# A change to a kernel

A Trainium2 kernel in raw Bass. Each change is traced through the code before it is run; then its result is given, and at the end why.

## The inputs

From the reference program:

~~~python
D_MODEL = 1024
BATCH = 1
SEQ = 256
DEPTH = 2
HEAD_DIM = 64
POOL_WIDTH = D_MODEL // 4
POOL_WINDOWS = (2, 4, 8, 16)
N_POOL_GROUPS = len(POOL_WINDOWS)
POOL_GC = POOL_WIDTH // N_POOL_GROUPS
ATTN_WIDTH = D_MODEL - POOL_WIDTH
N_ATTN_HEADS = ATTN_WIDTH // HEAD_DIM
DIL_PATTERNS = ((128, 1), (512, 4), (2048, 16))
HEADS_PER_PATTERN = N_ATTN_HEADS // len(DIL_PATTERNS)
ROT_DIM = HEAD_DIM // 4
ROPE_THETA = 500000.0
BLK = 128
D_FF = 4 * D_MODEL
PLE_DIM = 256
EPS = 1e-6
DEPTH_2 = 1
GRID_W = 64
CTX_LEN = 256
DN_HEADS = 4
DN_DK = 128
DN_DV = 128
DN_KEY = DN_HEADS * DN_DK
DN_VAL = DN_HEADS * DN_DV
DN_CONV = 3
CHUNK = 64
SC_WIDTH = 512
SC_CONV = 3
FN_GROUPS = 4
FN_GROUP_DIM = 128
FN_WIDTH = FN_GROUPS * FN_GROUP_DIM
N_BRANCH = 3
D_FF_2 = ((8 * D_MODEL // 3 + 255) // 256) * 256
IN_SIZES = (2 * DN_KEY + DN_VAL, DN_VAL, 4 * DN_HEADS, 3 * SC_WIDTH, FN_WIDTH)
N_IN = 2 * DN_KEY + DN_VAL + DN_VAL + 4 * DN_HEADS + 3 * SC_WIDTH + FN_WIDTH
def setup_inputs(seed=0):
    out = dict(first_inputs(seed))
    for name, value in second_inputs(seed + 1).items():
        if name != "x":
            out[name + "_2"] = value
    return out
def setup_inputs(seed=0):
    import zlib
    import numpy as np
    out = dict(_drawn_inputs(seed))
    spreads = {}
    factors = {'norm1': 4.89,
     'pool_scale': 5.317,
     'norm3': 200.0,
     'ctx_2': 34.408,
     'c_ctx_2': 52.512,
     'norm1_g_2': 6.743,
     'dn_onorm_g_2': 178.795,
     'b_gate_2': 8.0,
     'norm2_g_2': 64.0,
     'final_g_2': 28.112,
     'norm2': 7.203,
     'dn_a_log_2': 3.393,
     'dn_dt_bias_2': 3.375,
     'w_fn_out_2': 3.956}
    for name, (base, spread) in spreads.items():
        noise = np.random.default_rng([zlib.crc32(name.encode()), seed]).standard_normal(out[name].shape)
        drawn = base * np.exp(spread * noise) if base else spread * noise
        out[name] = jnp.asarray(drawn.astype(out[name].dtype))
    for name, factor in factors.items():
        out[name] = (out[name] * factor).astype(out[name].dtype)
    return out
~~~

## The kernel

This version passes the check below. Parts that the changes do not touch are left out, as marked.

~~~python
from contextlib import ExitStack
import numpy as np
import concourse.bass as bass
from concourse import mybir
F32 = mybir.dt.float32
F32R = mybir.dt.float32r
I32 = mybir.dt.int32
ALU = mybir.AluOpType
ACT = mybir.ActivationFunctionType
AX = mybir.AxisListType
P = 128
T = 256
TT = T // P
D = 1024
KT = D // P
DEPTH = 2
HEAD = 64
# ... lines 18 to 22 left out
FF = 4096
FF2 = 2816
DN_H = 4
GRID_W = 64
# ... lines 27 to 37 left out
CH = 2048
# ... lines 39 to 42 left out
UPS = FF // 256
# ... lines 44 to 47 left out
    at, out = 0, {}
# ... lines 49 to 68 left out
    half = ROT // 2
# ... lines 70 to 115 left out
    out, at = {}, DEPTH * LV
# ... lines 117 to 140 left out
class Banks:
    def __init__(self, full, free):
        self.full, self.free = full, free
# ... lines 144 to 146 left out
    def claim(self, pe, name, bank):
        assert name not in self.uses, name
        if self.n_use[bank] > 0:
            pe.wait_ge(self.free[bank], self.n_use[bank])
        self.uses[name] = bank
        self.fulls[name] = self.n_full[bank] + 1
        self.n_use[bank] += 1
        return bank
# ... lines 155 to 157 left out
    def bank(self, name):
        return self.uses[name]
# ... lines 160 to 162 left out
def ring(order):
    n = [0]
    def take():
        n[0] += 1
        return order[(n[0] - 1) % len(order)]
# ... lines 168 to 182 left out
CTX_LAYER = 1
# ... lines 184 to 199 left out
    for at, entry in ((0, ("mod", 2 * j)), (1, ("mod", 2 * j + 1)), (1, ("modr", j)), (2, ("modc", j))):
# ... lines 201 to 211 left out
class Stream:
    def __init__(self):
        self.chunks, self.at, self.split, self.direct = [], {}, {}, {}
    def add(self, name, src, n=CH, direct=False):
        self.at[name] = len(self.chunks)
# ... lines 217 to 219 left out
    def slot(self, name):
# ... lines 221 to 223 left out
    def piece(self, name, half):
        return (2 * self.split[name] + half) % PIECES
    def pieces(self, name, half=0):
        return 2 * self.split[name] + half + 1
# ... lines 228 to 231 left out
def two_blocks(nc, a, out):
    K, NK = const_columns()
    V, ROWS_A, NV = vec_columns()
    with ExitStack() as ctx:
        def sb(name, shape, dt=F32):
            return ctx.enter_context(nc.sbuf_tensor(name, shape, dt))
        sems = {}
        def S(name):
            if name not in sems:
                sems[name] = ctx.enter_context(nc.semaphore(name))
            return sems[name]
        kt = sb("consts_sb", [P, NK])
        vec = sb("vec_cols", [P, NV])
# ... lines 245 to 252 stand in the diff
        plo = sb("ple_lo", [P, 2, T], F32R)
        h = sb("h", [P, KT, T])
        rope_c = sb("rope_cos", [P, T])
        rope_s = sb("rope_sin", [P, T])
        state = sb("state", [P, 2, DN_H, P])
        modc = sb("mod_cols", [P, 48, 2])
        final_g = sb("final_gains", [P, 2, KT])
        gains = sb("mod_gains", [P, 3, KT])
        dn_rows = sb("dn_rows", [P, 16])
        neg_a = sb("neg_exp_a", [P, 8])
        mod_cond = sb("silu_c_cols", [P, KT, 32])
        w_ba = sb("w_ba", [P, KT + 1, 16])
        rstd_w = sb("rstd", [P, T + 4])
        rstd = rstd_w[:, 0:T]
        rstd_b = sb("rstd_b", [P, 2 * T])
        ARENA = 22400
        arena = sb("arena", [P, ARENA])
        ps = [ctx.enter_context(nc.psum_tensor(f"bank{b}", [P, 512], F32)) for b in range(8)]
        all_hi, all_lo = ([x[:, k, :] for k in range(KT)] for x in (xhi, xlo))
        in_hi = [yhi[:, k, :] for k in range(4)] + all_hi[4:]
# ... lines 273 to 289 left out
        def vcol(name, i=0):
            return vec[:, V[name] + i:V[name] + i + 1]
# ... lines 292 to 313 left out
        hi_ready, lo_ready, pieces_done = S("hi_ready"), S("lo_ready"), S("pieces_done")
        direct_done = S("direct_done")
        banks = Banks([S(f"bank_full{b}") for b in range(8)], [S(f"bank_free{b}") for b in range(8)])
# ... lines 317 to 325 left out
        def layer_src(layer):
# ... lines 327 to 334 left out
            up = [k_all(w_up, 256 * j) for j in range(UPS)]
# ... lines 336 to 356 left out
        st = Stream()
# ... lines 358 to 374 left out
        for layer in range(DEPTH):
# ... lines 376 to 389 left out
        def split_hi(act, name, halves=(0, 1)):
            n = st.width(name)
            for half in halves:
                slot = st.piece(name, half)
                if name == (0, 0) and half == 0:
                    act.wait_ge(S("first_half"), 16)
                elif name == (0, 0) or half == 0:
                    act.wait_ge(landed[st.slot(name)], st.loads(name))
                v = st.pieces(name, half) - PIECES
                if v > 0:
                    act.wait_ge(pieces_done, v)
                nc.scalar.activation(whi[:, slot, 0:n], raw[:, st.slot(name), n * half:n * (half + 1)],
                                     ACT.Copy).then_inc(hi_ready, 1)
        def split_lo(dve, name, halves=(0, 1)):
            n = st.width(name)
            for half in halves:
                slot = st.piece(name, half)
                dve.wait_ge(hi_ready, st.pieces(name, half))
                nc.vector.tensor_tensor(wlo[:, slot, 0:n], raw[:, st.slot(name), n * half:n * (half + 1)],
                                        whi[:, slot, 0:n].bitcast(F32), ALU.subtract).then_inc(lo_ready, 1)
        def ln_exp_tables():
            nc.scalar.preload_act_table_set("natural_log_exp_and_others")
        def three(pe, o, ahi, alo, bhi, blo, start, stop=False):
            nc.tensor.matmul(o, ahi, bhi, start=start, stop=False, skip_group_check=True)
            nc.tensor.matmul(o, ahi, blo, start=False, stop=False, skip_group_check=True)
            return nc.tensor.matmul(o, alo, bhi, start=False, stop=stop, skip_group_check=True)
        def tiles(x, first, n):
            return [x[:, first + i, :] for i in range(n)]
        def project(pe, name, out_tile, kts, act_hi, act_lo, wait_act=None, first=True, last=True):
            n = st.width(name)
            kp = max(kts // 2, 1)
            ms = n // kp // P
            for half in range(2):
                slot = st.piece(name, half)
                pe.wait_ge(lo_ready, st.pieces(name, half))
                for m in range(ms):
                    bank, c = out_tile(m)
                    o = ps[bank][:, c:c + T]
                    for k in range(kp):
                        f = half * kp + k
                        if wait_act and m == 0:
                            wait_act(f)
                        at = k * ms * P + m * P
                        mm = three(pe, o, whi[:, slot, at:at + P], wlo[:, slot, at:at + P],
                                   act_hi[f], act_lo[f],
# ... lines 435 to 440 stand in the diff
                pe.wait_ge(lo_ready, st.pieces(name, half))
                for n in range(2):
                    w = slice(512 * n, 512 * (n + 1))
                    for t in range(TT):
                        tok = slice(P * t, P * (t + 1))
                        mm = three(pe, ps[first_bank + 2 * n + t][:, :], hi[half][:, tok], lo[half][:, tok],
                                   whi[:, slot, w], wlo[:, slot, w], start=first and half == 0,
# ... lines 448 to 450 left out
                mm.then_inc(pieces_done, 1)
        def turn_rows(pe, use, bank, rows, c):
            b = banks.claim(pe, use, bank)
# ... lines 454 to 459 left out
        def project_whole(pe, name, bank, act):
            pe.wait_ge(landed[st.slot(name)], st.loads(name))
# ... lines 462 to 467 left out
        def project_tokens(pe, name, bank):
            for half in range(2):
                slot = st.piece(name, half)
                pe.wait_ge(lo_ready, st.pieces(name, half))
# ... lines 472 to 478 left out
                mm.then_inc(pieces_done, 1)
# ... lines 480 to 487 left out
        def pair(b):
            return ps[b][:, :].rearrange("p (m t) -> p m t", m=2)
# ... lines 490 to 537 left out
        def conv_middle(x, b, tile):
            for m in range(2):
                ins = nc.scalar.activation(x[:, tile + m, :], ps[b][:, T * m:T * (m + 1)], ACT.Identity,
                                           scale=vcol("dn_conv_w_2", 12 + tile + m))
            return ins
        def conv_sides(dve, x, b, tile, row):
# ... lines 544 to 549 left out
            for m in range(2):
                y, z = view(x[:, tile + m, :]), view(ps[b][:, T * m:T * (m + 1)])
                ins = nc.vector.scalar_tensor_tensor(y[:, :, 0:row - 1], z[:, :, 1:row],
# ... lines 553 to 556 left out
        def ba_rows_sum(b, terms):
            for i, (k, x) in enumerate(terms):
                at, w = 32 * (i % 4), w_ba_row[:, 16 * k:16 * k + 32]
                mm = nc.tensor.matmul(ps[b][at:at + 32, 0:T], w, x, start=i < 4, stop=i >= len(terms) - 4,
                                      skip_group_check=True)
# ... lines 562 to 572 left out
        def pe_lat_inputs(pe, take, columns):
            for i, (name, c) in enumerate(lat_tiles):
# ... lines 575 to 580 left out
                project(pe, ("post", i), lambda m: (b, T * m), KT, all_hi, all_lo,
                        (lambda f: pe.wait_ge(S("mt_act"), f + 1)) if i == 0 else None)
            pe_ba_turned(pe, "lat", scr[2], take)
        def pe_delta(pe, part, d_, take, fill):
            lat = part == "lat"
            told = lambda name, n: (S("dn_" + name), n + (CTX_TOLD[name] if lat else 0))
            C = lambda use: banks.claim(pe, f"{part}_{use}", take())
# ... lines 588 to 643 left out
            for lv in range(1, LEVELS):
                for n in range(TT):
                    pe.wait_ge(*told("X", 2 * (lv - 1) + n + 1))
# ... lines 647 to 671 left out
            for g in range(4):
                pe.wait_ge(*told("X", 2 * LEVELS))
# ... lines 674 to 727 left out
        def act_lat_inputs(act, copy_rows):
            split_hi(act, ("post", 1))
            copy_rows()
            for i, (name, c) in enumerate(lat_tiles):
                b = banks.bank(f"lat_{name}{c}")
                act.wait_ge(pieces_done, st.pieces(("post", i), 1))
# ... lines 734 to 741 left out
                nc.scalar.activation(pair_of, pair_of, ACT.Silu).then_inc(S("silu"), 1)
            ln_exp_tables()
        def act_delta(act, part, d_, fill, settle=None):
            lat = part == "lat"
            told = lambda name, n: (S("dn_" + name), n + (CTX_TOLD[name] if lat else 0))
            W = lambda use: banks.wait_full(act, f"{part}_{use}")
            bank = lambda use: banks.bank(f"{part}_{use}")
            free = lambda ins, b: ins.then_inc(banks.free[b], 1)
# ... lines 750 to 758 left out
            nc.scalar.activation(ba_t2, ba_t2, ACT.Ln, bias=1.0).then_inc(S("dn_ba2"), 1)
            fill("ba")
            for i in range(4 if lat else 2):
# ... lines 762 to 766 left out
                if lat and i < 2:
                    nc.scalar.activation(rs, rs, ACT.Exp, scale=-0.5, bias=lnq_col).then_inc(
# ... lines 769 to 803 left out
            def by_head(to, of, cols):
                for hh in range(DN_H):
                    ins = nc.scalar.activation(h4(to)[:, hh, :], of[:, hh, :], ACT.Copy, scale=cols[:, hh:hh + 1])
# ... lines 807 to 814 left out
            for lv in range(1, LEVELS):
# ... lines 816 to 822 left out
                for n in range(TT):
                    b = W(f"xz{lv}{n}")
                    ins = nc.scalar.activation(g_A[:, 2 + n, :], ps[b][:, :], ACT.Copy)
# ... lines 826 to 851 left out
        def dve_delta(dve, part, d_, fill):
            lat = part == "lat"
            told = lambda name, n: (S("dn_" + name), n + (CTX_TOLD[name] if lat else 0))
            W = lambda use: banks.wait_full(dve, f"{part}_{use}")
            bank = lambda use: banks.bank(f"{part}_{use}")
            free = lambda ins, b: ins.then_inc(banks.free[b], 1)
# ... lines 858 to 913 left out
            def key_products(i, g):
# ... lines 915 to 917 left out
                for hh in range(DN_H):
                    one = slice(P * hh, P * (hh + 1))
                    ins = nc.vector.scalar_tensor_tensor(g_A[:, g, one], ps[b][:, one], beta_of(g)[:, hh:hh + 1],
# ... lines 921 to 934 left out
            for i, g in enumerate(BY_CHUNK):
# ... lines 936 to 943 left out
                if lat:
# ... lines 945 to 949 left out
                    ins = nc.vector.tensor_tensor(g_dec[:, g, :], ps[b][:, :], g_dec[:, g, :], ALU.mult)
# ... lines 951 to 1073 left out
        L = Arena()
# ... lines 1075 to 1096 left out
        relu = [L(2, T) for _ in range(2)]
        relu2 = [L(2, T) for _ in range(2)]
# ... lines 1099 to 1126 left out
        D_LAT = Delta(small, sil, ktok, vtok, g_A, g_X, g_T, scr, Arena(DELTA_END)(2, 512), rstd_b[:, :])
# ... lines 1128 to 1135 left out
        gate = g_q.rearrange("p a b -> p (a b)").rearrange("p (k t) -> p k t", k=KT)
# ... lines 1137 to 1140 left out
        ff_s = [scr[0].rearrange("p (m t) -> p m t", m=2), scr[1].rearrange("p (m t) -> p m t", m=2)]
        ff_p = [D_LAT.kb[:, i, :].rearrange("p (m t) -> p m t", m=2) for i in range(2)]
        @block.tensor
        def _(pe):
# ... lines 1145 to 1152 left out
            def mod_chunk(i, take):
# ... lines 1154 to 1160 left out
                pe.wait_ge(landed[st.slot(name)], st.loads(name))
                for k in range(4):
                    mm = nc.tensor.matmul(ps[b][32 * k:32 * (k + 1), :], mod_cond[:, 4 * r + k, :],
                                          raw[:, st.slot(name), 512 * k:512 * (k + 1)], start=r == 0, stop=r == 1,
                                          skip_group_check=True)
# ... lines 1166 to 1175 left out
            take = ring(range(8))
# ... lines 1177 to 1188 left out
            for layer in range(DEPTH):
                W = lambda use: banks.wait_full(pe, (layer, use))
                low, high = ring([0, 1, 2, 3]), ring([4, 5, 6, 7] if layer else [6, 7, 4, 5])
                CL = lambda use: banks.claim(pe, (layer, use), low())
                C = lambda use: banks.claim(pe, (layer, use), high())
# ... lines 1194 to 1247 left out
                for kind, x in ATT[layer]:
# ... lines 1249 to 1256 left out
                    elif kind == "V":
# ... lines 1258 to 1261 left out
                        for i in range(2):
# ... lines 1263 to 1266 left out
                            nc.tensor.matmul(o[:, 0:T], vh[:, 0, :], pt[:, 0:T], start=True, stop=False,
                                             skip_group_check=True)
                            mm = nc.tensor.matmul(o[:, P:T], vh[:, 1, :], pt[:, T:T + P], start=False, stop=True,
                                                  skip_group_check=True)
# ... lines 1271 to 1278 left out
                    elif kind == "ctx":
                        project_whole(pe, ("ctx", x), banks.claim(pe, f"ctx_c{x}", high()), hc)
                    elif kind == "ba":
                        pe.wait_ge(S("hc_ready"), 4)
                        pe.wait_ge(S("w_ba_landed"), 16)
                        ba_rows_sum(banks.claim(pe, "ctx_ba_rows", high()), [(k, hc[:, k, :]) for k in range(KT)])
                if layer == CTX_LAYER:
# ... lines 1286 to 1290 left out
                def step():
                    s = todo.pop(0)
                    kind, j = KIND.get(s, ("out", s - 10))
                    if kind == "out":
                        b = C(f"out{j}")
# ... lines 1296 to 1304 stand in the diff
                        if j == 0:
                            for b in range(4):
                                banks.claim(pe, (layer, f"down{b}"), b)
                        wait("relu_act", j + 1, UPS)
                        project_rows(pe, (layer, s), 0, tiles(yhi, 2 * (j % 2), 2), tiles(ylo, 2 * (j % 2), 2),
                                     j == 0, j == UPS - 1, S("down_half"))
                    for kind, x in FFN_EXTRA[layer].get(s, []):
                        if kind == "mod":
                            mod_chunk(x, high)
                        elif kind == "modc":
                            mod_columns(x)
                if layer == CTX_LAYER:
                    pe_delta(pe, "ctx", D_CTX, high, filler("ctx", step))
# ... lines 1318 to 1320 left out
                for c in range(2):
                    for i in range(2):
                        banks.claim(pe, (layer, f"ple{2 * c + i}"), 4 + 2 * c + i)
                    project(pe, (layer, 46 + c), lambda m: (4 + 2 * c + m // 2, T * (m % 2)), 2, tiles(phi, 0, 2), tiles(plo, 0, 2))
# ... lines 1325 to 1334 left out
            take = ring(range(8))
            C = lambda use: banks.claim(pe, use, take())
# ... lines 1337 to 1357 left out
                project(pe, ("post", n_tiles + i), lambda m: (b, T * m), KT, all_hi, all_lo)
# ... lines 1359 to 1368 left out
            for g in range(4):
                pe.wait_ge(S("fn_u"), g // 2 + 1)
                for t in range(TT):
                    b = C(f"fch{g}{t}")
                    full(nc.tensor.matmul(ps[b][:, 0:T], fn_u[g // 2][:, g % 2, P * t:P * (t + 1)], col("dft_ch", 0, T),
                                          start=True, stop=True), b)
            for i in range(2):
                pe.wait_ge(S("o_sq"), i + 1)
                b = C(f"onorm{i}")
                full(nc.tensor.matmul(ps[b][:, :], ones, scr[i], start=True, stop=True), b)
            for c in range(2):
                pe.wait_ge(S("fn_ch"), 4 * (c + 1))
                b = C(f"fpos{c}")
                for i in range(2):
                    for t in range(TT):
                        o = ps[b][:, T * i:T * (i + 1)]
                        nc.tensor.matmul(o, fn_ch[:, t, 2 * c + i, 0:P], col("dft_cos", T * t, T),
                                         start=t == 0, stop=False, skip_group_check=True)
                        mm = nc.tensor.matmul(o, fn_ch[:, t, 2 * c + i, P:2 * P], col("dft_nsin", T * t, T),
                                              start=False, stop=t == TT - 1, skip_group_check=True)
# ... lines 1389 to 1396 stand in the diff
                    y0, y1 = C(f"y{n}{2 * i}"), C(f"y{n}{2 * i + 1}")
                    project(pe, ("post", l), lambda m: ((y0, y1)[m // 2], T * (m % 2)), 4, tiles(yhi, 0, 4), tiles(ylo, 0, 4))
                    l += 1
            def merged_input(f):
                if f == 4:
                    mod_chunk(20, take)
                    mod_chunk(21, take)
                pe.wait_ge(S("merged_act"), f + 1)
            for c in range(4):
                b = C(f"wo{c}")
                project(pe, ("post", l), lambda m: (b, T * m), KT, all_hi, all_lo, merged_input if c == 0 else None)
# ... lines 1408 to 1410 left out
            sum_tiles(C("norm2"), pre_x, "sq_tiles", 4, 2)
# ... lines 1412 to 1414 left out
            def ffn_out(j, l):
                if j == 0:
                    for b in range(4):
                        banks.claim(pe, f"ffo{b}", b)
                pe.wait_ge(S("ff_act"), j + 1)
                project_rows(pe, ("post", l), 0, tiles(yhi, 2 * (j % 2), 2), tiles(ylo, 2 * (j % 2), 2),
                             j == 0, j == nff - 1, S("ffo_half"))
# ... lines 1422 to 1430 stand in the diff
                if j:
                    ffn_out(j - 1, l)
                    l += 1
            ffn_out(nff - 1, l)
            for c in range(2):
# ... lines 1436 to 1439 left out
            sum_tiles(banks.claim(pe, "final2", 4), pre_x, "sq_tiles", 8, 2)
            for half in range(2):
                for t in range(TT):
                    c = 2 * half + t
                    pe.wait_ge(S("y_cols"), 4 * (half + 1))
                    b = C(f"y_out{c}")
# ... lines 1446 to 1449 left out
        def _(act):
            full = lambda use: banks.wait_full(act, use)
            free = lambda ins, b: ins.then_inc(banks.free[b], 1)
# ... lines 1453 to 1487 left out
            for layer in range(DEPTH):
# ... lines 1489 to 1491 left out
                done = lambda s: act.wait_ge(pieces_done, st.pieces((layer, s), 1))
# ... lines 1493 to 1524 left out
                nc.scalar.activation(phi[:, :, :], pair(b), ACT.Copy).then_inc(S("p_hi"), 1)
# ... lines 1526 to 1552 left out
                if layer == CTX_LAYER:
                    for c in range(2):
# ... lines 1555 to 1558 left out
                        for m in range(2):
                            k = 2 * c + m
                            ins = nc.scalar.activation(hc[:, k, :], ps[b][:, T * m:T * (m + 1)], ACT.Identity,
# ... lines 1562 to 1564 left out
                def values(c):
                    done(7 + c)
                    b = bank(f"v{c}")
                    for t in range(TT):
                        ins = nc.scalar.activation(v_t[:, t, 256 * c:256 * (c + 1)], ps[b][:, T * t:T * (t + 1)],
# ... lines 1570 to 1600 left out
                for kind, x in ATT[layer]:
# ... lines 1602 to 1608 left out
                    elif kind == "V":
                        b = W(f"pv{x}")
                        nc.scalar.activation(xhi[:, 2 + x, :], ps[b][:, 0:T], ACT.Copy).then_inc(S("cat_hi"), 1)
                    elif kind == "pool":
                        b = W("pool")
                        for i in range(2):
                            at = layer * LV + 24 + i
                            ins = nc.scalar.activation(xhi[:, i, :], ps[b][:, T * i:T * (i + 1)], ACT.Copy,
                                                       scale=vec[:, at:at + 1])
                        ins.then_inc(S("cat_hi"), 1)
# ... lines 1619 to 1625 left out
                if layer == CTX_LAYER:
                    act.wait_ge(S("conv"), 4)
                    kv = D_CTX.sil[:, 4:12, :]
                    nc.scalar.activation(kv, kv, ACT.Silu).then_inc(S("silu"), 1)
                    ln_exp_tables()
                todo = list(range(10, 46))
                def step():
                    s = todo.pop(0)
                    kind, j = KIND.get(s, ("out", s - 10))
                    if kind == "out":
                        if j < 3:
                            split_hi(act, chunk(layer, 12 + j))
                        else:
                            act.wait_ge(pieces_done, st.pieces((layer, 13), 0))
                            norm_hi("n2", KT, lambda k: wait("h2_ready", k // 2 + 1, 4) if k % 2 == 0 else None, range(4))
                            done(13)
                            norm_hi("n2", KT, lambda k: wait("h2_ready", k // 2 + 1, 4) if k % 2 == 0 else None, range(4, KT))
# ... lines 1643 to 1652 stand in the diff
                        if j == SSQ2_AT - 2:
                            square_tiles()
                        if j == SSQ2_AT:
                            b = W("ssq2")
                            free(nc.scalar.activation(inv_ms, ps[b][:, T:T + 4], ACT.Ln, scale=1.0 / D, bias=eps_col), b)
# ... lines 1658 to 1662 left out
                if layer == CTX_LAYER:
# ... lines 1664 to 1695 left out
                for c in range(4):
                    wait("gate_in", c + 1, 4)
                    nc.scalar.activation(update[c], update[c], ACT.Sigmoid).then_inc(S("gate_out"), 1)
# ... lines 1699 to 1705 left out
            done = lambda l: act.wait_ge(pieces_done, st.pieces(("post", l), 1))
            nxt = lambda l: split_hi(act, ("post", l + 1)) if ("post", l + 1) in st.split else None
            rms(W("norm1"), T, 1.0 / D, rstd[:, :], bias=col("eps2")).then_inc(S("post_rstd"), 1)
            for k in range(KT):
                act.wait_ge(S("mt"), k + 1)
                nc.scalar.activation(xhi[:, k, :], mt[:, k, :], ACT.Identity,
                                     bias=modc[:, k, 0:1]).then_inc(S("mt_hi"), 1)
# ... lines 1713 to 1753 left out
            for k in range(4):
                nc.scalar.activation(sc_y[:, k, :], sc_p[:, k, :], ACT.Identity, scale=vcol("sc_conv_w_2", 4 + k))
# ... lines 1756 to 1766 left out
            nc.scalar.activation(z_n, z_n, ACT.Silu).then_inc(S("lat_z"), 1)
            for c in range(2):
                b = W(f"fpos{c}")
                nc.scalar.activation(yhi[:, 2 * c:2 * c + 2, :], pair(b), ACT.Copy).then_inc(S("branch_hi"), 1)
# ... lines 1771 to 1787 stand in the diff
                        for i in range(2):
                            nc.scalar.activation(yhi[:, 2 * i:2 * i + 2, :], src[:, 2 * i:2 * i + 2, :],
                                                 ACT.Copy).then_inc(S("branch_hi"), 1)
                    l += 1
                for i in range(2):
                    nxt(l)
                    l += 1
            for k in range(KT):
                act.wait_ge(S("y_merged"), 8 + k // 2 + 1)
                nc.scalar.activation(xhi[:, k, :], merged[:, k, :], ACT.Copy).then_inc(S("merged_hi"), 1)
            for c in range(4):
                nxt(l)
# ... lines 1800 to 1803 left out
            rms(W("norm2"), T, 1.0 / D, rstd[:, :]).then_inc(S("post_rstd"), 1)
            for k in range(KT):
                act.wait_ge(S("mt"), KT + k + 1)
                nc.scalar.activation(xhi[:, k, :], mt[:, k, :], ACT.Identity,
                                     bias=modc[:, 24 + k, 0:1]).then_inc(S("mt_hi"), 1)
# ... lines 1809 to 1824 stand in the diff
                l += 1
                if j:
                    nxt(l)
                    l += 1
            nxt(l)
            for n in range(2):
                if n == 0:
                    act.wait_ge(S("ffo_half"), 1)
                else:
                    done(l)
# ... lines 1835 to 1846 left out
        def _(dve):
            v = nc.vector
            full = lambda use: banks.wait_full(dve, use)
            free = lambda ins, b: ins.then_inc(banks.free[b], 1)
            def squares(src, dst, out, name):
                v.tensor_tensor(dst, src, src, ALU.mult)
                dve.drain()
                v.tensor_reduce(out, dst.rearrange("p k t -> p t k"), AX.X, ALU.add).then_inc(S(name), 1)
# ... lines 1855 to 1924 left out
            for layer in range(DEPTH):
# ... lines 1926 to 1928 left out
                done = lambda s: dve.wait_ge(pieces_done, st.pieces((layer, s), 1))
# ... lines 1930 to 1936 left out
                def sum_squares(n):
# ... lines 1938 to 1942 left out
                    v.tensor_tensor(red, sq[:, 0, :], sq[:, 1, :], ALU.add).then_inc(S("ssq_in"), 1)
# ... lines 1944 to 1955 left out
                def rotated(s):
# ... lines 1957 to 1961 left out
                    v.tensor_tensor(dst, z_sin[s % 2], z_cos[s % 2], ALU.add).then_inc(S("qk_ready"), 1)
                def maxima(first, last):
                    for n in range(first, last):
# ... lines 1965 to 1969 left out
                        ins = v.tensor_tensor_reduce(prob[:, hd, P:384], ps[b][:, P:384], mask[:, P:384], 1.0, -3e38,
# ... lines 1971 to 1989 left out
                def weights(batch):
# ... lines 1991 to 2004 left out
                    for hd in heads(batch):
                        g, i = hd // HPG, hd % 2
                        for t in range(TT):
                            e = prob[:, hd, P * t:P * t + P * (t + 1)]
                            ins = v.tensor_scalar(e, e, fac[:, g, batch, i, t:t + 1], None, ALU.mult)
                        ins.then_inc(S("prob_ready"), 1)
# ... lines 2011 to 2033 left out
                if layer == CTX_LAYER:
                    for c in range(2, 4):
                        b = W(f"ctx{c}")
                        for m in range(2):
                            j = 2 * c + m
                            ins = v.tensor_scalar(hc[:, j, :], ps[b][:, T * m:T * (m + 1)], gains[:, 1, j:j + 1],
# ... lines 2040 to 2058 left out
                for kind, x in ATT[layer]:
# ... lines 2060 to 2072 left out
                    else:
                        b = bank("pool")
                        for i in range(2):
                            ins = v.scalar_tensor_tensor(xlo[:, i, :], ps[b][:, T * i:T * (i + 1)], gain(24 + i),
# ... lines 2077 to 2082 left out
                def step():
                    s = todo.pop(0)
                    kind, j = KIND.get(s, ("out", s - 10))
                    if kind == "out":
                        if j:
                            split_lo(dve, chunk(layer, 11 + j))
                        if j == 3:
                            dve.wait_ge(pieces_done, st.pieces((layer, 13), 0))
                            norm_lo("n2", KT, range(4))
                        done(s)
                        b = bank(f"out{j}")
                        hc_ = h[:, 2 * j:2 * j + 2, :]
                        free(v.tensor_tensor(hc_, hc_, pair(b), ALU.add), b)
                        dve.drain().then_inc(S("h2_ready"), 1)
                        if j == 3:
                            norm_lo("n2", KT, range(4, KT))
# ... lines 2099 to 2106 stand in the diff
                            S("relu_act"), 1)
                        if j == SSQ2_AT - 1:
                            sum_squares(2)
                    for kind, x in FFN_EXTRA[layer].get(s, []):
                        if kind == "modc":
                            mod_sum(x)
                if layer == CTX_LAYER:
# ... lines 2114 to 2118 left out
                for n in range(2):
                    if n == 0:
                        wait("down_half", 1, 1)
                    else:
                        done(45)
# ... lines 2124 to 2166 left out
            done = lambda l: dve.wait_ge(pieces_done, st.pieces(("post", l), 1))
            nxt = lambda l: split_lo(dve, ("post", l + 1)) if ("post", l + 1) in st.split else None
# ... lines 2169 to 2198 left out
            for i in range(2):
                o2 = o_n[:, 2 * i:2 * i + 2, :]
                v.tensor_tensor(ff_s[i], o2, o2, ALU.mult).then_inc(S("o_sq"), 1)
            grid = lambda x: x.rearrange("p (r w) -> p r w", w=GRID_W)
            dve.wait_ge(S("sc_conv1"), 1)
            for tap in (0, 2):
                for k in range(4):
                    x, y = grid(sc_p[:, k, :]), grid(sc_y[:, k, :])
                    to, of = (slice(1, GRID_W), slice(0, GRID_W - 1)) if tap == 0 else (slice(0, GRID_W - 1), slice(1, GRID_W))
# ... lines 2208 to 2218 left out
            v.scalar_tensor_tensor(o_n, o_n, vcol("dn_onorm_g_2"), z_n, ALU.mult, ALU.mult).then_inc(S("o_done"), 1)
            dve.drain()
            for c in range(2):
                b = bank(f"fpos{c}")
                dve.wait_ge(S("branch_hi"), c + 1)
                free(v.tensor_tensor(ylo[:, 2 * c:2 * c + 2, :], pair(b), yhi[:, 2 * c:2 * c + 2, :].bitcast(F32),
                                     ALU.subtract), b)
                dve.drain().then_inc(S("branch_act"), 1)
            def merged_lo(c):
                for k in (2 * c, 2 * c + 1):
                    dve.wait_ge(S("merged_hi"), k + 1)
                    v.tensor_tensor(xlo[:, k, :], merged[:, k, :], xhi[:, k, :].bitcast(F32), ALU.subtract).then_inc(
                        S("merged_act"), 1)
# ... lines 2232 to 2237 stand in the diff
                            dve.wait_ge(S("branch_hi"), 2 * n + i + 1)
                            s2 = slice(2 * i, 2 * i + 2)
                            v.tensor_tensor(ylo[:, s2, :], src[:, s2, :], yhi[:, s2, :].bitcast(F32),
                                            ALU.subtract).then_inc(S("branch_act"), 1)
                    l += 1
                for i in range(2):
                    nxt(l)
                    done(l)
                    dve.wait_ge(S("gate_sig"), 4 * (n + 1))
                    for c in (2 * i, 2 * i + 1):
                        b = bank(f"y{n}{c}")
                        s2 = slice(2 * c, 2 * c + 2)
                        if n == 0:
                            free(v.tensor_tensor(merged[:, s2, :], pair(b), gate[:, s2, :], ALU.mult), b)
                        else:
                            free(v.tensor_tensor(ff_s[c % 2], pair(b), gate[:, s2, :], ALU.mult), b)
                            dve.drain()
                            v.tensor_tensor(merged[:, s2, :], merged[:, s2, :], ff_s[c % 2], ALU.add)
                        dve.drain().then_inc(S("y_merged"), 1)
# ... lines 2257 to 2262 left out
            def residual(b, c, tile):
                for m in range(2):
                    k = 2 * c + m
                    ins = v.scalar_tensor_tensor(h[:, k, :], ps[b][:, T * m:T * (m + 1)], modc[:, tile + k, 0:1],
                                                 h[:, k, :], ALU.mult, ALU.add)
                free(ins, b)
                dve.drain().then_inc(S("h_res"), 1)
            for c in range(4):
                nxt(l)
                done(l)
                residual(bank(f"wo{c}"), c, 16)
                if c == 1:
                    mod_sum(10)
                l += 1
            dve.wait_ge(S("post_rstd"), 3)
# ... lines 2278 to 2293 stand in the diff
                v.tensor_tensor(ylo[:, y2, :], ff_p[j % 2], yhi[:, y2, :].bitcast(F32), ALU.subtract).then_inc(
                    S("ff_act"), 1)
                l += 1
                if j:
                    nxt(l)
                    l += 1
            for n in range(2):
                if n == 0:
                    dve.wait_ge(S("ffo_half"), 1)
                else:
                    done(l)
# ... lines 2305 to 2309 left out
            for k in range(KT):
                v.scalar_tensor_tensor(h[:, k, :], h[:, k, :], vcol("final_g_2", k), rstd[:, :], ALU.mult,
# ... lines 2312 to 2355 left out
        def _(sp):
            def slot_free(n):
# ... lines 2358 to 2360 left out
                if before in st.split:
                    sp.wait_ge(lo_ready, st.pieces(before, 1))
# ... lines 2363 to 2377 left out
            def turn_halves(layer, s):
# ... lines 2379 to 2382 left out
                for i in range(2):
                    for to, of in ((0, half), (half, 0)):
                        to, of = HEAD * i + to, HEAD * i + of
                        sp.dma_start(z_sin[s % 2][to:to + half], z_raw[s % 2][of:of + half]).then_inc(
# ... lines 2387 to 2423 left out
~~~

## The check

Each version is built for the chip and then run in the instruction-level simulator with its race detector on. The run must end, and the outputs must be finite and agree with the reference within bounds. A version can fail by a data race, a semaphore race, a deadlock, NaN or inf, wrong values, a read of memory that it has not written, or a refusal by the build. The simulator fills memory that was never written with NaN and refuses most reads of bytes that still belong to an earlier tile.

## Change 1, to the kernel above

~~~diff
--- before.py
+++ after.py
@@ -245,8 +245,8 @@
         raw = sb("w_raw", [P, RAW, CH])
         whi = sb("w_hi", [P, PIECES, PW], F32R)
         wlo = sb("w_lo", [P, PIECES, PW], F32R)
-        xhi = sb("act_hi", [P, KT, T], F32R)
-        xlo = sb("act_lo", [P, KT, T], F32R)
+        xall = sb("act_parts", [P, 2, KT, T], F32R)
+        xhi, xlo = xall[:, 0], xall[:, 1]
         yhi = sb("side_hi", [P, 4, T], F32R)
         ylo = sb("side_lo", [P, 4, T], F32R)
         phi = sb("ple_hi", [P, 2, T], F32R)
@@ -435,6 +435,25 @@
                                    start=first and half == 0 and k == 0 and c == 0,
                                    stop=last and half == 1 and k == kp - 1)
                 mm.then_inc(pieces_done, 1)
+        def project_wide(pe, name, two_banks, wait_act=None):
+            for half in range(2):
+                slot = st.piece(name, half)
+                pe.wait_ge(lo_ready, st.pieces(name, half))
+                for m in range(2):
+                    o = ps[two_banks[m]]
+                    for k in range(4):
+                        f, at = 4 * half + k, 256 * k + P * m
+                        if wait_act and m == 0:
+                            wait_act(f)
+                        nc.tensor.matmul(pair(two_banks[m]), whi[:, slot, at:at + P], xall[:, :, f, :],
+                                         start=f == 0, stop=False, skip_group_check=True)
+                        mm = nc.tensor.matmul(o[:, 0:T], wlo[:, slot, at:at + P], xhi[:, f, :], start=False,
+                                              stop=f == KT - 1, skip_group_check=True)
+                mm.then_inc(pieces_done, 1)
+        def claim_two(pe, use, take):
+            return [banks.claim(pe, f"{use} {m}", take()) for m in range(2)]
+        def both_halves(to, b):
+            return nc.vector.tensor_reduce(to, ps[b][:, :].rearrange("p (s t) -> p t s", s=2), AX.X, ALU.add)
         def project_rows(pe, name, first_bank, hi, lo, first, last, half_way):
             for half in range(2):
                 slot = st.piece(name, half)
@@ -1296,9 +1315,12 @@
                         project(pe, (layer, s), lambda m: (b, T * m), KT, all_hi, all_lo,
                                 cat_ready if j == 0 else None)
                     elif kind == "up":
-                        b = C(f"up{j}")
-                        project(pe, (layer, s), lambda m: (b, T * m), KT, all_hi, all_lo,
-                                (lambda f: wait("n2_act", f + 1, KT)) if j == 0 else None)
+                        first_act = (lambda f: wait("n2_act", f + 1, KT)) if j == 0 else None
+                        if layer == CTX_LAYER:
+                            b = C(f"up{j}")
+                            project(pe, (layer, s), lambda m: (b, T * m), KT, all_hi, all_lo, first_act)
+                        else:
+                            project_wide(pe, (layer, s), [C(f"up{j} {m}") for m in range(2)], first_act)
                         if j == SSQ2_AT:
                             ssq("ssq2", 2, C("ssq2"))
                     else:
@@ -1389,8 +1411,7 @@
                 full(mm, b)
             for n in range(3):
                 for c in range(4):
-                    b = C(f"gate{n}{c}")
-                    project(pe, ("post", l), lambda m: (b, T * m), KT, all_hi, all_lo)
+                    project_wide(pe, ("post", l), claim_two(pe, f"gate{n}{c}", take))
                     l += 1
                 pe.wait_ge(S("branch_act"), 2 * (n + 1))
                 for i in range(2):
@@ -1422,9 +1443,8 @@
             high = ring([4, 5, 6, 7])
             for j in range(nff):
                 for x in "ab":
-                    b = banks.claim(pe, f"ff{x}{j}", high())
-                    project(pe, ("post", l), lambda m: (b, T * m), KT, all_hi, all_lo,
-                            (lambda f: pe.wait_ge(S("mt_act"), KT + f + 1)) if j == 0 and x == "a" else None)
+                    project_wide(pe, ("post", l), claim_two(pe, f"ff{x}{j}", high),
+                                 (lambda f: pe.wait_ge(S("mt_act"), KT + f + 1)) if j == 0 and x == "a" else None)
                     if j == 0 and x == "a":
                         mod_columns(11)
                     l += 1
@@ -1643,10 +1663,11 @@
                         return
                     split_hi(act, chunk(layer, s + 1))
                     if kind == "up":
-                        done(s)
-                        b = bank(f"up{j}")
-                        free(nc.scalar.activation(relu[j % 2], pair(b), ACT.Relu), b)
-                        act.drain().then_inc(S("relu"), 1)
+                        if layer == CTX_LAYER:
+                            done(s)
+                            b = bank(f"up{j}")
+                            free(nc.scalar.activation(relu[j % 2], pair(b), ACT.Relu), b)
+                            act.drain().then_inc(S("relu"), 1)
                         wait("relu2", j + 1, UPS)
                         nc.scalar.activation(yhi[:, 2 * (j % 2):2 * (j % 2) + 2, :], relu2[j % 2],
                                              ACT.Copy).then_inc(S("relu_hi"), 1)
@@ -1771,17 +1792,14 @@
             for n, br in enumerate((2, 1, 0)):
                 for c in range(4):
                     nxt(l)
-                    done(l)
-                    b = bank(f"gate{n}{c}")
-                    if n and c == 0:
-                        act.wait_ge(S("y_merged"), 4 * n)
+                    act.wait_ge(S("gate_sum"), 4 * n + c + 1)
                     for m in range(2):
-                        ins = nc.scalar.activation(gate[:, 2 * c + m, :], ps[b][:, T * m:T * (m + 1)], ACT.Sigmoid,
-                                                   bias=vcol("b_gate_2", KT * br + 2 * c + m))
+                        k = 2 * c + m
+                        ins = nc.scalar.activation(gate[:, k, :], gate[:, k, :], ACT.Sigmoid,
+                                                   bias=vcol("b_gate_2", KT * br + k))
+                    ins.then_inc(S("gate_sig"), 1)
                     if n == 2 and c == 3:
                         ln_exp_tables()
-                    free(ins, b)
-                    act.drain().then_inc(S("gate_sig"), 1)
                     if n and c == 0:
                         src = (sc_y, o_n)[n - 1]
                         act.wait_ge(S("sc_done") if n == 1 else S("o_done"), 1)
@@ -1809,16 +1827,12 @@
             mod_copy(11)
             for j in range(FF2 // 256):
                 nxt(l)
-                done(l)
-                b = bank(f"ffa{j}")
-                if j >= 2:
-                    act.wait_ge(S("ff_p"), j - 1)
-                free(nc.scalar.activation(ff_s[j % 2], pair(b), ACT.Silu), b)
-                act.drain().then_inc(S("ff_s"), 1)
+                l += 1
+                nxt(l)
+                act.wait_ge(S("ff_sum"), j + 1)
+                nc.scalar.activation(ff_s[j % 2], ff_s[j % 2], ACT.Silu).then_inc(S("ff_s"), 1)
                 if j == FF2 // 256 - 1:
                     ln_exp_tables()
-                l += 1
-                nxt(l)
                 act.wait_ge(S("ff_p"), j + 1)
                 nc.scalar.activation(yhi[:, 2 * (j % 2):2 * (j % 2) + 2, :], ff_p[j % 2], ACT.Copy).then_inc(
                     S("ff_hi"), 1)
@@ -2099,8 +2113,17 @@
                         return
                     split_lo(dve, chunk(layer, s + 1))
                     if kind == "up":
-                        wait("relu", j + 1, UPS)
-                        v.tensor_tensor(relu2[j % 2], relu[j % 2], relu[j % 2], ALU.mult).then_inc(S("relu2"), 1)
+                        if layer == CTX_LAYER:
+                            dve.wait_ge(S("relu"), j + 1)
+                            v.tensor_tensor(relu2[j % 2], relu[j % 2], relu[j % 2], ALU.mult).then_inc(S("relu2"), 1)
+                        else:
+                            done(s)
+                            for m in range(2):
+                                b = bank(f"up{j} {m}")
+                                free(both_halves(relu[j % 2][:, m, :], b), b)
+                            dve.drain()
+                            v.scalar_tensor_tensor(relu2[j % 2], relu[j % 2], 0.0, relu[j % 2], ALU.max,
+                                                   ALU.mult).then_inc(S("relu2"), 1)
                         wait("relu_hi", j + 1, UPS)
                         y2 = slice(2 * (j % 2), 2 * (j % 2) + 2)
                         v.tensor_tensor(ylo[:, y2, :], relu2[j % 2], yhi[:, y2, :].bitcast(F32), ALU.subtract).then_inc(
@@ -2232,6 +2255,11 @@
             for n in range(3):
                 for c in range(4):
                     nxt(l)
+                    done(l)
+                    for m in range(2):
+                        b = bank(f"gate{n}{c} {m}")
+                        free(both_halves(gate[:, 2 * c + m, :], b), b)
+                    dve.drain().then_inc(S("gate_sum"), 1)
                     if n and c == 0:
                         src = (sc_y, o_n)[n - 1]
                         for i in range(2):
@@ -2278,16 +2306,22 @@
             modulated(h, lambda k: gains[:, 2, k:k + 1], lambda k: modc[:, 24 + k, 0:1], ("mt", "mt_hi"), "mt_act", KT)
             for j in range(FF2 // 256):
                 nxt(l)
+                done(l)
+                for m in range(2):
+                    b = bank(f"ffa{j} {m}")
+                    free(both_halves(ff_s[j % 2][:, m, :], b), b)
+                dve.drain().then_inc(S("ff_sum"), 1)
                 l += 1
                 nxt(l)
                 if j == 0:
                     mod_sum(11)
                 done(l)
+                for m in range(2):
+                    b = bank(f"ffb{j} {m}")
+                    free(both_halves(ff_p[j % 2][:, m, :], b), b)
+                dve.drain()
                 dve.wait_ge(S("ff_s"), j + 1)
-                b = bank(f"ffb{j}")
-                if j >= 2:
-                    dve.drain()
-                free(v.tensor_tensor(ff_p[j % 2], ff_s[j % 2], pair(b), ALU.mult), b)
+                v.tensor_tensor(ff_p[j % 2], ff_s[j % 2], ff_p[j % 2], ALU.mult)
                 dve.drain().then_inc(S("ff_p"), 1)
                 dve.wait_ge(S("ff_hi"), j + 1)
                 y2 = slice(2 * (j % 2), 2 * (j % 2) + 2)
~~~

### Trace

1. Hunks in diff order.
 - `xall` [P, 2, KT, T] F32R replaces `xhi`/`xlo`, which become views of it.
 - `project_wide`, `claim_two` and `both_halves` are added: two banks per projection, and a DVE reduce from PSUM.
 - PE `up`: layer 0 goes wide, with names `up{j} 0/1` from `high`; layer 1 is unchanged.
 - PE gates: wide, from `take`. PE ffa/ffb: wide, from `high` = [4,5,6,7].
 - ACT `up`: relu, its free and `S("relu")` remain only in layer 1.
 - ACT gates: wait `gate_sum`, in-place sigmoid, `gate_sig` on the second activation; `done`, the `y_merged` wait, the bank free and the drain go.
 - ACT ff: wait `ff_sum`, in-place Silu on `ff_s`.
 - DVE `up`, gates and ff: reductions, bank frees and new signals.

2. Shapes and size. The two old tensors held 2·8·256·4 bytes per partition = 16 KiB; `xall` holds the same. `xall[:, 0]` is [P, KT, T], so `xhi[:, k, :]` and `all_hi` still index as before. The moving operand `xall[:, :, f, :]` is [P, 2, 256], 512 elements, and `pair(bank)` is 512 fp32, one bank. The Trainium skill gives 128×512 as the limit for the moving operand and one bank for the output, so it is legal. Weights and activations are both F32R.

3. Is the weight column right? `project` uses `at = k * ms * P + m * P` with kp = 8//2 = 4. The old output `lambda m: (b, T * m)` fills one bank with m = 0, 1, so ms = 2 and `at` = 256k + 128m, exactly the new form. At half 1, k = 3, m = 1: at = 896, f = 7, ending at 1024.

4. Is the accumulation right? At f = 0 the wide matmul has start, clears the bank and writes both halves: whi·xhi in columns 0:256, whi·xlo in 256:512. The wlo·xhi matmul has start=False and adds to columns already written. For f = 1..7 both accumulate. Each m has its own bank, so half 1 does not disturb m = 0. Summing the halves gives the three products of `three`. Columns 256:512 never see stop=True. The skill page on PSUM says `last_mm` has no observable effect; the calls carry `skip_group_check=True`, and the PV code already leaves columns 0:P without a stop. The question closes.

5. Are activations present before the wider read? For up0, `wait_act(f)` waits `n2_act` f+1; the old `three` read both `act_hi[f]` and `act_lo[f]` behind that same wait. ffa0 keeps its `mt_act` wait KT+f+1. The read is of two separated rows, f of hi and f of lo, while DVE may still write row f+1. The bytes are disjoint; only a detector that took the enclosing range would object.

6. `both_halves` reads one PSUM tensor in fp32, viewed "p t s", reduces the innermost axis of 2 and writes [P, 256]. `mod_sum` already reduces a rearranged view along AX.X. One PSUM input on VectorE is legal. `gate`, `ff_s`, `ff_p` and `relu` are written as fp32-valued tiles; their allocation lines are left out, though `arena` is F32.

7. Layer 0 up, DVE. j = 0: `done(s)` waits for all of PE's pieces, then two reductions into `relu[0]`, each freeing its own bank, drain, then (max(x,0))·x into `relu2[0]`, which is relu². j = 2 rewrites `relu[0]`: its only reader was DVE at j = 0, with j = 1's drain between. `relu2[0]` at j = 2: ACT read it at j = 0, and DVE waited `relu_hi` 1. j = 15 is the same with index 1.

8. ACT in layer 0 dropped `done(s)`. Could it overwrite `yhi` while PE reads down j-2? ACT waits `relu2` j+1, which DVE signals only after its own `done(s)`, and PE finishes matmuls in order, so down j-2 has finished. This closes.

9. Counts of `relu`. Layer 0 adds none now; layer 1 is CTX_LAYER and adds one per j, so `dve.wait_ge(S("relu"), j + 1)` is exact. `relu2` and `relu_hi` still count in both layers with `wait(..., UPS)`. ACT's first layer 1 write to `relu[0]` follows its layer 0 waits on `relu2`, after DVE's last reads of it in the `up` steps.

10. Banks in layer 0. Ring [6,7,4,5] (phase depends on hidden claims): up j takes two and, where no other claim comes between, up j+1 the other two, up j+2 the first two again. DVE frees both banks in the step of up j. At SSQ2_AT PE takes three; the next up takes the fourth and the first bank of the preceding up, freed by DVE in a step that does not wait for PE's next step. `ssq2` is freed by ACT in that step. No cycle appears. The banks used by `mod_columns` are left out.

11. Gates. n = 0, c = 0: DVE `nxt`, `done(l)`, reduces banks `gate00 0` and `gate00 1` into `gate[:, 0]` and `gate[:, 1]`, drain gives `gate_sum` 1; ACT waits 1, applies sigmoid with bias, `gate_sig` 1. Middle, n = 1, c = 0: DVE rewrites `gate[:, 0:2]` after its own n = 0 multiplications and drains; ACT's n = 0 sigmoids preceded those through `gate_sig` 4. ACT waits `gate_sum` 5. Last: 12 on both sides. `gate_sig` sits on the second activation; the skill states ScalarE is strict FIFO, and existing code signals the same way from the last of a loop (`cat_hi` for pool). The first sigmoid's completion rests on that in-order behaviour.

12. The lost `y_merged` wait also guarded `yhi` before ACT writes branch n. `gate_sum` 4n+1 comes after DVE's `done(l)` for gate n0, later on PE than both y projections of n-1, so PE has finished reading. DVE's reads of `yhi` for n-1 precede its drain. For the first gate write, memory of `g_q`: ACT's older uses precede `branch_hi` 2, which DVE has waited for.

13. Gate bank cycle: four gates use eight banks, y uses four. y00 reuses banks DVE freed at gate 0; gate 1,0 reuses those of gate 0,2. DVE frees them with no wait on later PE work. DVE needs `branch_hi` at n, c = 0, which ACT gives after `gate_sum`, already signalled. No loop.

14. ff. j = 0: ffa in banks 4,5, ffb in 6,7. DVE splits b, `done(a)`, writes `ff_s[0]`, `ff_sum` 1, then `nxt`, `done(b)`, writes `ff_p[0]`, drain, waits `ff_s` 1. ACT splits b, then the next name, waits `ff_sum` 1, Silu, `ff_s` 1, waits `ff_p` 1. Could ACT's second `nxt` block? Its split waits on earlier pieces, and `PIECES` is left out, but the old code did this split before its own wait for `ff_p`; DVE reaches `ff_sum` independently of it. `l` advances a, b, then output for j > 0 on all engines. j = 2: `ff_s[0]` was last read by DVE at j = 0; `ff_p[0]` was read by ACT before `ff_hi` 1, waited for by DVE. j = 10, the last, is alike. The in-place multiply of `ff_p` follows a drain.

15. PSUM collisions: every DVE reduction follows `done` of both banks' writes, and PE's next start in a bank waits for `free`, counted per claim. ACT no longer touches these banks.

16. No fault was found. The riskiest access is PE's `xall[:, :, f, :]` in up0 while later rows are being written, closed by the `n2_act` f+1 wait and disjoint bytes; next is `gate` changing owner between DVE and ACT, closed by `gate_sum` and `gate_sig`. The remaining doubt lies in hidden bank use by `mod_columns` and hidden aliases. The forecast is a pass.

Verdict before the run: it passes the check (chance of passing: 80 in 100).

### Result

The version passed the check. It also gave the right result on a Trainium2 chip.

## Why change 1 passed

A near version deadlocked:

~~~text
DeadlockException: Deadlock detected!
simulate(): machine quiescent with 48 timeline(s) still parked — deadlock:
  core 0 I-10585: parked on SemWait { wait: SyncWait { sync_type: semaphore, id: 238, ant_name: Some("gate_sum"), wait_mode: sem_ge_imm, wait_value: Some(5), wait_reg: None }, receive_overhead_ns: 8 }
  core 0 I-13070: parked on SemWait { wait: SyncWait { sync_type: semaphore, id: 237, ant_name: Some("branch_hi"), wait_mode: sem_ge_imm, wait_value: Some(3), wait_reg: None }, receive_overhead_ns: 7 }
[cut]
~~~

From that version to this one:

~~~diff
--- before.py
+++ after.py
@@ -2256,4 +2256,9 @@
                 for c in range(4):
                     nxt(l)
+                    done(l)
+                    for m in range(2):
+                        b = bank(f"gate{n}{c} {m}")
+                        free(both_halves(gate[:, 2 * c + m, :], b), b)
+                    dve.drain().then_inc(S("gate_sum"), 1)
                     if n and c == 0:
                         src = (sc_y, o_n)[n - 1]
@@ -2263,9 +2268,4 @@
                             v.tensor_tensor(ylo[:, s2, :], src[:, s2, :], yhi[:, s2, :].bitcast(F32),
                                             ALU.subtract).then_inc(S("branch_act"), 1)
-                    done(l)
-                    for m in range(2):
-                        b = bank(f"gate{n}{c} {m}")
-                        free(both_halves(gate[:, 2 * c + m, :], b), b)
-                    dve.drain().then_inc(S("gate_sum"), 1)
                     l += 1
                 for i in range(2):
~~~

The place most likely to break is the n = 1, c = 0 trip of the gate loop, where DVE and ACT each need a signal from the other. ACT first runs `act.wait_ge(S("gate_sum"), 4 * n + c + 1)`, value 5, and only afterwards copies the branch into `yhi` and increments `branch_hi`. DVE in the same trip runs `dve.wait_ge(S("branch_hi"), 2 * n + i + 1)`, value 3 for i = 0.

In this version DVE first passes `done(l)`, reduces the two gate banks and issues `dve.drain().then_inc(S("gate_sum"), 1)`. ACT therefore gets 5, applies the sigmoids, raises `branch_hi`, and DVE continues. `done(l)` needs only PE's gate projection, which precedes PE's `branch_act` wait in program order.

The near version had the reduction block after the branch block. DVE would wait for `branch_hi` 3 before signalling `gate_sum` 5, and ACT would wait for 5 before giving 3. Of the 48 parked timelines, the lines printed show those two waits, I-10585 on `gate_sum` 5 and I-13070 on `branch_hi` 3; it does not name their engines, but the code does. At n = 0 there is no branch block, so four increments got through.

The deciding rule is from the code: each queue reaches its increment only after its earlier wait.

The trace in hindsight. Step 13 decided it: "which ACT gives after `gate_sum`, already signalled" is the order that the near version reversed, and step 11 has the matching value 5. Step 16 nevertheless ranked the `xall` read first.

Step 6 is false in "their allocation lines are left out" as to `relu`: `relu = [L(2, T) for _ in range(2)]` is printed, though `Arena` itself is not.

Step 8 relies on the chunk order in `KIND`, step 10 on the hidden claims around the `high` ring, step 12 on hidden older uses of `g_q`, and step 14 on `PIECES`. The pass settles these for the simulator, and the right result on a Trainium2 chip agrees. Step 5's doubt about the detector taking an enclosing range is settled too.

To carry over. When a change makes one engine produce what another consumed directly from PSUM, check for each loop trip that the new increment stands before any wait on a signal the consumer gives only after that increment, especially where a block runs only from the second outer trip on.
